# A change to a kernel

A Trainium2 kernel in raw Bass. Each change is traced through the code before it is run; then its result is given, and at the end why.

## The inputs

From the reference program:

~~~python
D_MODEL = 1024
BATCH = 1
SEQ = 2048
DEPTH = 1
MIX_WIDTH = D_MODEL
GROUP_WIDTH = MIX_WIDTH // 4
ATTN_HEADS = 4
ATTN_QK_DIM = GROUP_WIDTH // ATTN_HEADS // 2
ATTN_V_DIM = 2 * ATTN_QK_DIM
Q_BLOCK = 128
CONF_KERNEL = 31
SHORT_KERNEL = 3
POOL_WINDOWS = (2, 4, 8, 16)
POOL_GROUPS = len(POOL_WINDOWS)
POOL_GROUP_DIM = GROUP_WIDTH // POOL_GROUPS
D_FF = 4 * D_MODEL
EPS = 1e-6
N_MOD = 6
A_QK = ATTN_HEADS * 2 * ATTN_QK_DIM
A_V = ATTN_HEADS * ATTN_V_DIM
B_IN = 2 * GROUP_WIDTH
C_IN = 3 * GROUP_WIDTH
D_IN = GROUP_WIDTH
IN_WIDTH = 2 * A_QK + A_V + B_IN + C_IN + D_IN
IN_SPLITS = (A_QK, 2 * A_QK, 2 * A_QK + A_V, 2 * A_QK + A_V + B_IN, 2 * A_QK + A_V + B_IN + C_IN)
kernel_name = 'hybrid_parallel_headgroup_adaln_trunk'
_drawn_inputs = setup_inputs
def setup_inputs(seed: int = 0) -> dict:
    key = jax.random.key(seed)
    ks = jax.random.split(key, 24)
    f32 = jnp.float32
    nrm = lambda k, shape, sd: jax.random.normal(k, shape, f32) * sd
    L = DEPTH
    return {
        'x': nrm(ks[0], (BATCH, SEQ, D_MODEL), 1.0),
        'c': nrm(ks[1], (BATCH, D_MODEL), 1.0),
        'w_ada': nrm(ks[2], (L, D_MODEL, N_MOD * D_MODEL), D_MODEL ** -0.5),
        'b_ada': nrm(ks[3], (L, N_MOD * D_MODEL), 0.02),
        'norm1_g': 1.0 + nrm(ks[4], (L, D_MODEL), 0.02),
        'norm2_g': 1.0 + nrm(ks[5], (L, D_MODEL), 0.02),
        'w_in': nrm(ks[6], (L, D_MODEL, IN_WIDTH), D_MODEL ** -0.5),
        'w_out': nrm(ks[7], (L, MIX_WIDTH, D_MODEL), MIX_WIDTH ** -0.5),
        'q_norm_g': 1.0 + nrm(ks[8], (L, ATTN_QK_DIM), 0.02),
        'k_norm_g': 1.0 + nrm(ks[9], (L, ATTN_QK_DIM), 0.02),
        'lam_params': nrm(ks[10], (L, 4, ATTN_QK_DIM), 0.1),
        'attn_sub_g': 1.0 + nrm(ks[11], (L, ATTN_V_DIM), 0.02),
        'conf_dw_w': nrm(ks[12], (L, CONF_KERNEL, GROUP_WIDTH), CONF_KERNEL ** -0.5),
        'conf_dw_b': nrm(ks[13], (L, GROUP_WIDTH), 0.02),
        'conf_ln_g': 1.0 + nrm(ks[14], (L, GROUP_WIDTH), 0.02),
        'conf_ln_b': nrm(ks[15], (L, GROUP_WIDTH), 0.02),
        'short_conv_w': nrm(ks[16], (L, SHORT_KERNEL, GROUP_WIDTH), SHORT_KERNEL ** -0.5),
        'pool_w': nrm(ks[17], (L, POOL_GROUPS, POOL_GROUP_DIM, POOL_GROUP_DIM), POOL_GROUP_DIM ** -0.5),
        'pool_scale': 1.0 + nrm(ks[18], (L, GROUP_WIDTH), 0.1),
        'w_ff1': nrm(ks[19], (L, D_MODEL, D_FF), D_MODEL ** -0.5),
        'w_ff2': nrm(ks[20], (L, D_FF, D_MODEL), D_FF ** -0.5),
    }
def setup_inputs(seed=0):
    import zlib
    import numpy as np
    out = dict(_drawn_inputs(seed))
    spreads = {}
    factors = {'norm1_g': 3.268,
     'norm2_g': 14.17,
     'q_norm_g': 23.894,
     'k_norm_g': 22.683,
     'lam_params': 8.0,
     'attn_sub_g': 64.0,
     'conf_dw_b': 64.0,
     'conf_ln_g': 64.0,
     'conf_ln_b': 64.0,
     'pool_scale': 8.0}
    for name, (base, spread) in spreads.items():
        noise = np.random.default_rng([zlib.crc32(name.encode()), seed]).standard_normal(out[name].shape)
        drawn = base * np.exp(spread * noise) if base else spread * noise
        out[name] = __import__('jax').numpy.asarray(drawn.astype(out[name].dtype))
    for name, factor in factors.items():
        out[name] = (out[name] * factor).astype(out[name].dtype)
    return out
~~~

## The kernel

This version passes the check below. Parts that the changes do not touch are left out, as marked.

~~~python
from contextlib import ExitStack
import concourse.bass as bass
from concourse import mybir
F32 = mybir.dt.float32
F32R = mybir.dt.float32r
ALU = mybir.AluOpType
ACT = mybir.ActivationFunctionType
AX = mybir.AxisListType
P = 128
SEQ = 2048
D = 1024
DC = D // P
NT = SEQ // P
HALF = SEQ // 2
HT = HALF // P
BLK = 512
NB = HALF // BLK
GW = 256
GC = GW // P
# ... lines 20 to 27 left out
POOL_HALO = 16
NEG = -1.0e30
Q0, K0, V0, VAL0, GATE0, BG0, CG0, XC0, UD0 = range(0, 9 * GW, GW)
ITEMS = [("q", Q0), ("k", K0), ("v", V0), ("gate", GATE0), ("val", VAL0), ("ud", UD0),
         ("cg", CG0), ("xc", XC0), ("bg", BG0)]
NI = len(ITEMS)
ITEM = DC * GW
KC_OUT = 4
FG = D_FF // GW
C_ITEMS = KC_OUT + 2 * FG
BROADCASTS = 8
R_C, R_B, R_N1, R_N2 = 0, 8, 56, 64
R_DWB, R_LNG, R_LNB, R_PSC, R_END1 = 72, 74, 76, 78, 80
R_DWW, R_SW, R_END2 = 0, 62, 68
def projections():
# ... lines 43 to 56 stand in the diff
STEPS = UNITS + 7
def att_stage(u, k):
    for j in range(NT // 4):
        if u == 4 * HEADS * (j + 1) + 3 + ((0, 1, 3, 6, 7) if j < NT // 4 - 1 else (0, 0, 1, 2, 3))[k]:
            return j
    return None
def fills_of(u):
    out = [("stack", u // HEADS + 1, u % HEADS)] if u // HEADS + 1 < NT else []
    out += [("ln", 1, s) for s in (0, 1) if u == LN_STEP + 2 * s]
    return out + [("att", j, f) for j in range(NT // 4) for f in range(GC) if att_stage(u, 3 + f) == j]
FILLS = [("stack", 0, f) for f in range(4)] + [x for u in range(STEPS) for x in fills_of(u)]
# ... lines 68 to 70 left out
def splits_at(u):
    return [(n, a) for n in range(1, NT) for a in range(2) if u == max(0, 4 * n - 6 + 2 * a)]
# ... lines 73 to 78 left out
def running(counts):
    out = [0]
    for n in counts:
        out.append(out[-1] + n)
# ... lines 83 to 85 left out
def trunk(nc, x, c, w_ada, b_ada, norm1_g, norm2_g, w_in, w_out, q_norm_g, k_norm_g, lam_params,
# ... lines 87 to 89 left out
    with ctx:
        KB = 1024
        base = 16512
        def sb(name, kb, shape, dt=F32):
            return nc.alloc_sbuf_tensor_at("sb_" + name, shape, dt, offset=base + int(kb * KB))
# ... lines 95 to 110 left out
        gain1 = sb("gain1", 5.1875, [P, DC])
        shift1 = sb("shift1", 5.25, [P, DC])
# ... lines 113 to 121 left out
        h_hi = sb("h_hi", 14, [P, DC, HALF], F32R)
        h_lo = sb("h_lo", 46, [P, DC, HALF], F32R)
# ... lines 124 to 126 left out
        gated = sb("gated", 126, [P, GC, HALF])
        acc = sb("acc", 134, [P, GC, HALF])
        h_tmp = sb("h_tmp", 150, [P, DC, P])
        conf = sb("conf", 154, [P, GC, TAPS - 1 + HALF])
# ... lines 131 to 137 stand in the diff
        ln_rs = [sb(f"ln_rs{h}", k, [P, BLK]) for h, k in enumerate((176.5, 148))]
        stage = [sb(f"stage{s}", 179 + 2 * s, [P, BLK]) for s in range(2)]
        ud = sb("ud", 183, [P, GC, POOL_HALO + BLK])
        win_a = sb("win_a", 187.25, [P, POOL_HALO + BLK])
# ... lines 142 to 151 left out
        att = sb("att", 150, [P, NT, GW])
        v_sb = sb("v_sb", 166, [P, NT, GW])
# ... lines 154 to 164 left out
        u_hi = sb("u_hi", 182, [P, 2, HALF], F32R)
        u_lo = sb("u_lo", 190, [P, 2, HALF], F32R)
# ... lines 167 to 186 left out
        x_ld = [sem(f"x_ld{s}") for s in range(2)]
# ... lines 188 to 192 left out
        proj_ready = sem("proj_ready")
        qsq_ready, qss_ready, qrms_ready, qn_ready = [sem(n) for n in (
            "qsq_ready", "qss_ready", "qrms_ready", "qn_ready")]
        qkv_st = [sem(f"qkv_st{s}") for s in range(2)]
        v_ready, gated_ready, conf_ready, conv_ready, prod_ready, short_ready = [sem(n) for n in (
            "v_ready", "gated_ready", "conf_ready", "conv_ready", "prod_ready", "short_ready")]
        lnd_ready, lnsq_ready, lnsd_ready, lnz_ready, lny_ready, lnsig_ready, lnout_ready = [sem(n) for n in (
            "lnd_ready", "lnsq_ready", "lnsd_ready", "lnz_ready", "lny_ready", "lnsig_ready", "lnout_ready")]
# ... lines 201 to 218 left out
        OUTS = projections()
        OUT_NO = {o: n for n, o in enumerate(OUTS)}
        def bank(o):
            return psum[:, 2 + o % RING, :]
        def chan_no(h, cc, b):
            return (h * NB + b) * GC + cc
        def prob(u, m, c0, n):
            s = u % 3
            if u // HEADS < NT // 2:
                return scores[s][:, 0, m * HALF + c0:m * HALF + c0 + n]
# ... lines 229 to 235 left out
        def ln_bank(h, b, s):
            return psum[:, 7, :] if (h, b) == (1, 1) else bank(OUT_NO["ln", h, b, s])
        def ln_summed(h, b, s):
            return (x_fill, FILL_NO["ln", 1, s] + 1) if (h, b) == (1, 1) else (proj_ready, OUT_NO["ln", h, b, s] + 1)
        def ln_read(h, b, s):
            if (h, b) == (1, 1):
                return x_read, FILL_NO["ln", 1, s] + 1
            return (lnsd_ready if s else lnd_ready), h * NB + b + 1
        def released(o):
            kind, h, a, b = OUTS[o]
            if kind == "qk":
                return qn_ready, h * HT + a + 1
            if kind == "v":
                return v_ready, h * HT // 2 + a // 2 + 1
            if kind == "ln":
                return ln_read(h, a, b)
            n = chan_no(h, a, b)
            if kind in ("gate", "cg"):
                return gated_ready, n + h * NB * GC + (NB * GC if kind == "cg" else 0) + 1
            return {"ud": ud_ready, "pool": poolout_ready, "val": conf_ready, "xc": prod_ready,
                    "bg": short_ready}[kind], n + 1
# ... lines 257 to 265 left out
        def used(w):
            h, i = divmod(w, NI)
            if i < 3:
                last = ("v", h, HT - 2, 0) if i == 2 else ("qk", h, HT - 1, 0)
            else:
                last = (ITEMS[i][0], h, GC - 1, NB - 1)
            return proj_ready, OUT_NO[last] + 1
# ... lines 273 to 284 left out
        def stores_of_stage(n, short):
            return (2 * NB * GC * (n // (NB * GC)) + NB * GC * short + n % (NB * GC)) // 2
# ... lines 287 to 298 left out
        def wo_loaded(hc, i):
            if hc == 0 and i < 3:
                return (wx_ld[i - 1], 16) if i else (w_ld, (2 * NI + 1) * 16)
            return loaded(2 * NI + hc * C_ITEMS + i)
# ... lines 303 to 310 left out
        def _(sp):
# ... lines 312 to 330 left out
            def load_w_in(w):
                if w:
                    raw_free(w)
                c0 = ITEMS[w % NI][1]
                sp.dma_start(by_k8(w_raw[:, :]), w_in_v[:, :, c0:c0 + GW]).then_inc(w_ld, 16)
            for k in range(DC):
# ... lines 337 to 339 left out
                if k in (4, 5):
                    sp.dma_start(x_in[k - 4][:, :], x_v[:, k - 4, :]).then_inc(x_ld[k - 4], 16)
# ... lines 342 to 345 left out
            def load_x(n):
                if n >= 2:
                    sp.wait_ge(xt_ready, n - 1)
                sp.dma_start(x_in[n % 2][:, :], x_v[:, n, :]).then_inc(x_ld[n % 2], 16)
# ... lines 350 to 361 left out
            def store_qk(n):
                sp.wait_ge(qk_ready, n + 1)
                s = slot_of_qk(n)
                sp.dma_start(qkv_v[:, n, 0:2 * GW], qkv_out[s][:, :]).then_inc(qkv_st[s], 16)
            def store_v(h, t):
                s = slot_of_v(h, t)
# ... lines 368 to 375 stand in the diff
                        sp.wait_ge(ready, n + 1)
                        sp.dma_start(mix_v[:, chunk + cc, t0:t0 + BLK], stage[n % 2][:, :]).then_inc(stage_st[n % 2], 16)
            def store_ln(h, b):
                blk = slice(b * BLK, (b + 1) * BLK)
                sp.wait_ge(lnout_ready, GC * (NB * h + b + 1))
                sp.dma_start(mix_v[:, 2:4, h * HALF + b * BLK:h * HALF + (b + 1) * BLK], acc[:, :, blk]).then_inc(ln_st[b], 16)
# ... lines 382 to 390 left out
            load_w_in(1)
            for h in range(2):
                w0 = h * NI
                for t in range(HT):
# ... lines 395 to 402 stand in the diff
                        load_w_in(w0 + 3)
                    if t % 2 == 0:
                        load_ada(h, t // 2)
                store_turn(h * HT + HT - 2)
# ... lines 407 to 419 left out
                load_bias(h)
                load_w_in(w0 + 8)
                if h == 0:
                    load_w_in(NI)
# ... lines 424 to 429 stand in the diff
                    sp.wait_ge(ada_used, 2 * DC)
                    load_qk(0)
                    load_qk(1)
                store_mixer(h, 4, short_ready)
            store_ln(1, 0)
            for s in range(2):
                sp.wait_ge(stage_st[s], 16 * 4 * NB * GC // 2)
            sp.wait_ge(proj_ready, len(OUTS))
            sp.wait_ge(mod2_ready, 2)
            sp.wait_ge(h_ready, NT)
            def load_w_out(hc, i):
                w = 2 * NI + hc * C_ITEMS + i
# ... lines 442 to 450 left out
            for i in range(2, NT):
# ... lines 452 to 462 left out
            for j in range(NT // 4 - 1):
# ... lines 464 to 473 left out
            store_att(NT // 4 - 1)
            load_w_out(0, 3)
            for hc in range(2):
                w0 = 2 * NI + hc * C_ITEMS
# ... lines 478 to 513 left out
            sp.wait_ge(out_st, 16 * NT)
        @block.gpsimd
        def _(pool):
# ... lines 517 to 525 left out
            link(pool.memset(h_tmp[:, 0, :], 0.0))
            pool.affine_select(out=h_tmp[:, 0, :], in_=h_tmp[:, 0, :], compare_op=ALU.is_ge, fill=NEG,
# ... lines 528 to 539 left out
            def windows(n, cc):
# ... lines 541 to 544 left out
                u = ud[:, cc, :]
# ... lines 546 to 552 left out
            def ln_out(h, b):
                for cc in range(GC):
                    pool.wait_ge(lnsig_ready, chan_no(h, cc, b) + 1)
                    y = acc[:, cc, b * BLK:(b + 1) * BLK]
                    pool.tensor_tensor(out=y, in0=y, in1=ln_sig[h][cc][:, :], op=ALU.mult).then_inc(lnout_ready, 1)
            def modulation(h, k):
                if k:
                    pool.wait_ge(ada_scaled, 2 * (h * (DC - 1) + k))
                    if k == 1:
                        pool.wait_ge(ada_used, h * DC + 1)
                    for n, acc_k in enumerate(mod_sums(h)):
                        last = pool.tensor_tensor(out=acc_k, in0=acc_k, in1=ada[:, n * D:(n + 1) * D], op=ALU.add)
                    last.then_inc(ada_used, 1)
                    pool.wait_ge(ada_used, h * DC + k + 1)
            for h in range(2):
                for t in range(HT):
                    norm_gain(h * HT + t)
# ... lines 570 to 578 stand in the diff
                modulation(h, 7)
                if h:
                    pool.wait_ge(mod2_mm, 3)
                for b in range(NB):
                    for cc in range(GC):
# ... lines 584 to 592 left out
            for u in range(STEPS):
# ... lines 594 to 598 left out
                if j is not None and j < NT // 4 - 1:
# ... lines 600 to 609 left out
        def _(act):
            A = nc.scalar.activation
            def w_head(w, s, ready, before, raw=w_raw):
                act.wait_ge(*ready)
                if before is not None:
                    act.wait_ge(*before)
                A(w_hi[s][:, :], raw[:, :], ACT.Copy).then_inc(whi_ready, 1)
            def w_in_head(w):
                w_head(w, w % 3, (w_ld, 16 * (w + 1)), used(w - 3) if w >= 3 else None)
            def rms_root(n):
                act.wait_ge(ms_ready, n + 1)
                A(stat[:, 4 * (n % 2) + 3:4 * (n % 2) + 4], stat[:, 4 * (n % 2) + 2:4 * (n % 2) + 3],
                  ACT.Sqrt, bias=eps_col).then_inc(rms_ready, 1)
            def modulate(n, tmp, gain, shift):
                act.wait_ge(xt_ready, n + 1)
                if n:
                    act.wait_ge(h_ready, n)
                for k in range(DC):
                    last = A(tmp[:, k, :], ps_t[:, k, :], ACT.Identity, scale=gain[:, k:k + 1], bias=shift[:, k:k + 1])
                last.then_inc(hmod_ready, 1)
            def h_head(n, tmp):
                act.wait_ge(hmod_ready, n + 1)
                t = n % HT
                A(h_hi[:, :, t * P:(t + 1) * P], tmp[:, :, :], ACT.Copy).then_inc(hhi_ready, 1)
            act.wait_ge(const_ready, 1)
            A(ident_r[:, :], ident[:, :], ACT.Copy)
            A(mask_r[:, :], h_tmp[:, 0, :], ACT.Copy).then_inc(act_chain, 1)
# ... lines 637 to 640 left out
            A(silu_c[:, :], col1[:, R_C:R_B], ACT.Sigmoid).then_inc(sigc_ready, 1)
# ... lines 642 to 644 left out
            rms_root(0)
            rms_root(1)
            w_in_head(0)
            w_in_head(1)
            act.wait_ge(mod1_ready, 1)
            modulate(0, h_tmp, gain1, shift1)
            h_head(0, h_tmp)
            def qk_square(n):
                o = OUT_NO["qk", n // HT, n % HT, 0]
                act.wait_ge(proj_ready, o + 1)
# ... lines 655 to 661 left out
            def ln_square(h, b):
                act.wait_ge(*ln_read(h, b, 0))
                if h or b:
                    act.wait_ge(lnout_ready, GC * (h * NB + b))
                A(ln_sq[h][:, :, :], acc[:, :, b * BLK:(b + 1) * BLK], ACT.Square).then_inc(lnsq_ready, 1)
            def ln_root(h, b):
                act.wait_ge(*ln_summed(h, b, 1))
                A(ln_rs[h][:, :], ln_bank(h, b, 1), ACT.Sqrt, bias=eps_col).then_inc(ln_read(h, b, 1)[0], 1)
            def ln_silu(h, b):
                m, blk = h * NB + b, slice(b * BLK, (b + 1) * BLK)
                act.wait_ge(lnz_ready, m + 1)
                for cc in range(GC):
                    y, n = acc[:, cc, blk], GC * m + cc
                    A(y, y, ACT.Identity, scale=col1[:, R_LNG + cc:R_LNG + cc + 1],
                      bias=col1[:, R_LNB + cc:R_LNB + cc + 1]).then_inc(lny_ready, 1)
                for cc in range(GC):
                    act.wait_ge(lny_ready, GC * m + cc + 1)
                    A(ln_sig[h][cc][:, :], acc[:, cc, blk], ACT.Sigmoid).then_inc(lnsig_ready, 1)
            def each_block(kind, h, evacuate, middle=lambda: None):
                for b in range(NB):
                    if b:
                        middle()
                    for cc in range(GC):
                        o = OUT_NO[kind, h, cc, b]
                        act.wait_ge(proj_ready, o + 1)
                        evacuate(o, cc, b, chan_no(h, cc, b))
            def to_ud(o, cc, b, n):
                if n >= GC:
                    act.wait_ge(halo_saved, n - GC + 1)
                A(ud[:, cc, POOL_HALO:], bank(o), ACT.Copy).then_inc(ud_ready, 1)
            def to_gated(func):
                def evacuate(o, cc, b, n):
                    A(gated[:, cc, b * BLK:(b + 1) * BLK], bank(o), func).then_inc(gated_ready, 1)
                return evacuate
# ... lines 696 to 699 left out
            def scale_ada(h, k):
                act.wait_ge(ada_ld, 32 * (h * DC + k + 1))
                if h and k == 0:
                    act.wait_ge(mod2_ready, 1)
                    act.wait_ge(halo_saved, NB * GC)
                for n, acc_k in enumerate(mod_sums(h)):
                    w = ada[:, n * D:(n + 1) * D]
                    ins = A(w if k else acc_k, w, ACT.Copy, scale=silu_c[:, k:k + 1])
                    if k:
                        ins.then_inc(ada_scaled, 1)
                if k == 0:
                    ins.then_inc(ada_used, 1)
            def copy_v(h, t):
                o, s = OUT_NO["v", h, t, 0], slot_of_v(h, t)
                act.wait_ge(proj_ready, o + 1)
                if stores_before_v(h, t):
                    act.wait_ge(qkv_st[s], 16 * stores_before_v(h, t))
                A(qkv_out[s][:, :], bank(o), ACT.Copy).then_inc(v_ready, 1)
            for h in range(2):
# ... lines 719 to 729 stand in the diff
                        copy_v(h, t - 2)
                    if t == 0:
                        w_in_head(w0 + 2)
                    if t == HT - 1:
# ... lines 734 to 756 stand in the diff
                    ln_root(0, 1)
                    ln_silu(0, 1)
                scale_ada(h, 7)
                w_in_head(w0 + 7)
                each_block("ud", h, to_ud)
                w_in_head(w0 + 8)
                act.wait_ge(conf_ready, NB * GC * (h + 1))
                each_block("cg", h, to_gated(ACT.Copy))
                each_block("pool", h, to_pool_stage)
# ... lines 766 to 774 stand in the diff
                    ln_silu(1, 0)
            def split_head(n, a):
                hi, lo = heads_tails(a)
                if a == 0:
# ... lines 779 to 783 left out
            def read_fill(x):
                kind, i, f = FILLS[x]
                if kind == "ln":
                    if f:
                        ln_root(1, 1)
                    return
                act.wait_ge(x_fill, x + 1)
                if kind == "stack":
# ... lines 792 to 814 left out
            def wo_head(hc, i, before):
                w_head(2 * NI + hc * C_ITEMS + i, wo_slot(hc, i), wo_loaded(hc, i), before, wo_raw(hc, i))
# ... lines 817 to 823 left out
            act.wait_ge(proj_ready, len(OUTS))
            for x in range(4):
                read_fill(x)
            for u in range(STEPS):
                for n, a in splits_at(u):
                    split_head(n, a)
                if u == LN_STEP + 1:
                    ln_square(1, 1)
                if u == LN_STEP + 4:
                    ln_silu(1, 1)
# ... lines 834 to 849 left out
            for hc in range(2):
                w0 = 2 * NI + hc * C_ITEMS
# ... lines 852 to 864 left out
                for t in range(HT):
                    n = NT + n0 + t
                    if 2 <= t + 1 < HT:
                        mix_head(n0 + t + 1)
                    if t:
                        modulate(n - 1, h_tmp2, gain2, shift2)
                        h_head(n - 1, h_tmp2)
                    if t + 1 < HT:
                        rms_root(n)
# ... lines 874 to 883 left out
                rms_root(NT + n0 + HT - 1)
                modulate(NT + n0 + HT - 1, h_tmp2, gain2, shift2)
                h_head(NT + n0 + HT - 1, h_tmp2)
                ff2_head(0, 0, True)
                act.wait_ge(h_ready, NT + n0 + HT)
# ... lines 889 to 925 left out
                before = (ff1_mm, 4 * FG - 4), (ff2_mm, 16 * FG - 16)
                group(FG - 1, 1, ahead=(lambda: hc or wo_head(1, 0, before[0]), lambda: hc or wo_head(1, 1, before[1])))
        @block.vector
        def _(dve):
# ... lines 930 to 937 left out
            def mean_square(n, src):
                s = 4 * (n % 2)
                V.bn_stats(bn[:, 0, :], src[:, 0:BLK])
                link(V.bn_stats(bn[:, 1, :], src[:, BLK:D]))
                link(V.bn_aggr(stat[:, s:s + 2], bn[:, :, :].rearrange("p a b -> p (a b)")))
                V.scalar_tensor_tensor(out=stat[:, s + 2:s + 3], in0=stat[:, s:s + 1], scalar=stat[:, s:s + 1],
                                       in1=stat[:, s + 1:s + 2], op0=ALU.mult, op1=ALU.add).then_inc(ms_ready, 1)
            def normalise(n, src, dst):
                s = 4 * (n % 2)
                dve.wait_ge(rms_ready, n + 1)
                link(V.reciprocal(stat[:, 8:9], stat[:, s + 3:s + 4]))
                V.tensor_scalar(dst, src, stat[:, 8:9], None, ALU.mult).then_inc(xn_ready, 1)
            def h_tail(n, tmp):
                t = n % HT
                dve.wait_ge(hhi_ready, n + 1)
                tok = slice(t * P, (t + 1) * P)
                V.tensor_tensor(out=h_lo[:, :, tok], in0=tmp[:, :, :], in1=f32(h_hi[:, :, tok]),
                                op=ALU.subtract).then_inc(h_ready, 1)
# ... lines 956 to 965 left out
            def columns(rows, n, tmp):
                blocks = tmp.rearrange("p (m c) -> p m c", c=P)
                link(V.tensor_tensor(out=blocks, in0=rows.rearrange("p a n -> p (a n)").rearrange("p (m c) -> p m c", c=P),
                                     in1=ident[:, :].rearrange("p (o c) -> p o c", o=1).to_broadcast([P, n, P]), op=ALU.mult))
                link(V.tensor_reduce(out=diag_sum[:, 0:n], in_=blocks, axis=AX.X, op=ALU.add))
# ... lines 971 to 988 left out
            for n in range(2):
                dve.wait_ge(x_ld[n], 16)
                mean_square(n, x_in[n])
                normalise(n, x_in[n][:, :], x_in[n][:, :])
# ... lines 993 to 995 left out
            V.tensor_tensor(out=shift1[:, :], in0=diag_sum[:, 0:DC], in1=col1[:, R_B:R_B + 8], op=ALU.add)
            link(V.tensor_tensor(out=gain1[:, :], in0=diag_sum[:, DC:2 * DC], in1=col1[:, R_B + 8:R_B + 16], op=ALU.add))
            V.scalar_tensor_tensor(out=gain1[:, :], in0=gain1[:, :], scalar=1.0, in1=col1[:, R_N1:R_N2],
                                   op0=ALU.add, op1=ALU.mult).then_inc(mod1_ready, 1)
            V.memset(conf[:, :, 0:TAPS - 1], 0.0)
            V.memset(ud[:, :, 0:POOL_HALO], 0.0)
            link(V.memset(halo2[:, :, :], 0.0))
            h_tail(0, h_tmp)
# ... lines 1004 to 1008 left out
            def qk_normalise(n):
# ... lines 1010 to 1012 left out
                if stores_before_qk(n):
                    dve.wait_ge(qkv_st[s], 16 * stores_before_qk(n))
                r = small[:, 64:80].rearrange("p (a o) -> p a o", o=1).to_broadcast([P, 2 * MAPS, QKD])
                V.tensor_tensor(out=qkv_out[s][:, :].rearrange("p (a d) -> p a d", d=QKD),
                                in0=bank(OUT_NO["qk", n // HT, n % HT, 0]).rearrange("p (a d) -> p a d", d=QKD),
                                in1=r, op=ALU.mult).then_inc(qn_ready, 1)
            def conv_taps(h):
                for b in range(NB):
                    marks = []
                    dve.wait_ge(conf_ready, NB * GC * h + GC * (b + 1))
                    for j in range(TAPS):
                        for cc in range(GC):
# ... lines 1025 to 1035 left out
                            else:
                                marks.append(mark(ins))
                            yield
                dve.wait_ge(conv_ready, NB * (h + 1))
                link(V.tensor_copy(conf[:, :, 0:TAPS - 1], conf[:, :, HALF:HALF + TAPS - 1]))
            def pump(taps, n):
                for _ in range(n):
                    next(taps, None)
            def ln_sub(h, b):
                blk, mean = slice(b * BLK, (b + 1) * BLK), ln_bank(h, b, 0)
                dve.wait_ge(*ln_summed(h, b, 0))
                V.tensor_tensor(out=acc[:, 0, blk], in0=acc[:, 0, blk], in1=mean, op=ALU.subtract)
                V.tensor_tensor(out=acc[:, 1, blk], in0=acc[:, 1, blk], in1=mean,
                                op=ALU.subtract).then_inc(ln_read(h, b, 0)[0], 1)
            def ln_scale(h, b):
                blk, rs = slice(b * BLK, (b + 1) * BLK), ln_rs[h][:, :]
                dve.wait_ge(*ln_read(h, b, 1))
                link(V.reciprocal(rs, rs))
                V.tensor_tensor(out=acc[:, 0, blk], in0=acc[:, 0, blk], in1=rs, op=ALU.mult)
                V.tensor_tensor(out=acc[:, 1, blk], in0=acc[:, 1, blk], in1=rs, op=ALU.mult).then_inc(lnz_ready, 1)
            def pooled(h, cc, b):
                n = chan_no(h, cc, b)
                dve.wait_ge(win_ready, n + 1)
                y = pool_in[:, cc, b * BLK:(b + 1) * BLK]
                first = POOL_HALO if h == b == 0 else 0
                for part, win in ((slice(0, 64), win_a), (slice(64, P), win_b)):
                    if first:
                        link(V.tensor_tensor(out=win[part, POOL_HALO:2 * POOL_HALO], in0=win[part, POOL_HALO:2 * POOL_HALO],
                                             in1=inv_first[part, cc, :], op=ALU.mult))
                        V.tensor_tensor(out=y[part, 0:first], in0=win[part, POOL_HALO:2 * POOL_HALO],
                                        in1=ud[part, cc, POOL_HALO:2 * POOL_HALO], op=ALU.subtract)
                    last = V.scalar_tensor_tensor(out=y[part, first:BLK], in0=win[part, POOL_HALO + first:],
                                                  scalar=inv_win[part, cc:cc + 1], in1=ud[part, cc, POOL_HALO + first:],
# ... lines 1069 to 1071 left out
                V.tensor_copy(ud[:, cc, 0:POOL_HALO], ud[:, cc, BLK:BLK + POOL_HALO]).then_inc(halo_saved, 1)
            def in_prod(h, cc, b):
                o = OUT_NO["xc", h, cc, b]
                dve.wait_ge(proj_ready, o + 1)
                dve.wait_ge(gated_ready, (2 * h + 1) * NB * GC + GC * b + cc + 1)
                V.tensor_tensor(out=prod[:, cc, STAPS - 1 + b * BLK:STAPS - 1 + (b + 1) * BLK], in0=bank(o),
                                in1=gated[:, cc, b * BLK:(b + 1) * BLK], op=ALU.mult).then_inc(prod_ready, 1)
            def short(h, cc, b):
# ... lines 1080 to 1089 left out
                o = OUT_NO["bg", h, cc, b]
                dve.wait_ge(proj_ready, o + 1)
                V.tensor_tensor(out=y, in0=y, in1=bank(o), op=ALU.mult).then_inc(short_ready, 1)
            def read_norm_vector(h):
                dve.wait_ge(mod2_mm, 2 * h + 1)
                columns(psum[:, 0:2, :], DC, h_tmp[:, :, :].rearrange("p k t -> p (k t)"))
                r = R_B + (3 + h) * DC
                vector = V.scalar_tensor_tensor(out=(gain2 if h else shift2)[:, :], in0=diag_sum[:, 0:DC], scalar=float(GW),
                                                in1=col1[:, r:r + DC], op0=ALU.mult, op1=ALU.add)
                if h:
                    link(vector)
                    vector = V.scalar_tensor_tensor(out=gain2[:, :], in0=gain2[:, :], scalar=1.0, in1=col1[:, R_N2:R_DWB],
                                                    op0=ALU.add, op1=ALU.mult)
                vector.then_inc(norm_read, 1)
            def read_gate(h):
                dve.wait_ge(mod2_mm, 2 * h + 2)
# ... lines 1106 to 1143 stand in the diff
                    dve.wait_ge(proj_ready, o + 1)
                    dve.wait_ge(gated_ready, 2 * h * NB * GC + GC * b + cc + 1)
                    V.tensor_tensor(out=conf[:, cc, TAPS - 1 + b * BLK:TAPS - 1 + (b + 1) * BLK], in0=bank(o),
                                    in1=gated[:, cc, blk], op=ALU.mult).then_inc(conf_ready, 1)
                    if (cc, b) == (GC - 1, 0):
# ... lines 1149 to 1172 stand in the diff
                for cc, b in blocks:
# ... lines 1174 to 1185 stand in the diff
                i, s = u // HEADS, u % 3
                nch = len(sc_chunks(i))
                if u >= 3:
                    dve.wait_ge(at_mm, AT_NO[u - 2])
# ... lines 1190 to 1219 left out
            def wo_tail(hc, i):
                w_tail(2 * NI + hc * C_ITEMS + i, wo_slot(hc, i), wo_raw(hc, i))
            for u in range(STEPS):
                if u == NT // 2 * HEADS:
                    for b in range(NB):
# ... lines 1225 to 1231 left out
                pump(taps, 4 if u < 6 else 9 * TAPS)
                if u == LN_STEP:
                    ln_sub(1, 1)
                if u == LN_STEP + 3:
                    ln_scale(1, 1)
# ... lines 1237 to 1242 left out
                if j is not None:
                    dve.wait_ge(arms_ready, j + 1)
                    V.reciprocal(ams[:, 32:48], ams[:, 16:32]).then_inc(arcp_ready, 1)
                    if j == NT // 4 - 1:
# ... lines 1247 to 1255 left out
            for hc in range(2):
                w0 = 2 * NI + hc * C_ITEMS
# ... lines 1258 to 1261 left out
                for t in range(HT):
# ... lines 1263 to 1266 left out
                    for cb in range(2):
# ... lines 1268 to 1274 left out
                        if t and cb == 0:
                            h_tail(NT + n - 1, h_tmp2)
                    if t == HT - 1:
                        w_tail(w0 + KC_OUT, 0)
                    mean_square(NT + n, x_new[:, t, :])
                    if t:
                        dve.wait_ge(xt_ready, NT + n)
                    normalise(NT + n, x_new[:, t, :], xn2[:, :])
# ... lines 1283 to 1289 left out
                h_tail(NT + n0 + HT - 1, h_tmp2)
# ... lines 1291 to 1346 left out
        def _(pe):
# ... lines 1348 to 1355 left out
            def transposes(n, src):
                pe.wait_ge(xn_ready, n + 1)
                if n:
                    pe.wait_ge(hmod_ready, n)
                for k in range(DC):
                    ins = nc.tensor.transpose(ps_t[:, k, :], src[:, k * P:(k + 1) * P], ident[:, :])
                ins.then_inc(xt_ready, 1)
# ... lines 1363 to 1374 left out
            transposes(0, x_in[0])
            def free(o):
                if o >= RING:
                    pe.wait_ge(*released(o - RING))
            def item_ready(w):
                pe.wait_ge(wlo_ready, w + 1)
            def w8(w, part):
                return by_k8(part[w % 3][:, :])
            def project_rows(h, t, w, dst):
# ... lines 1384 to 1398 stand in the diff
                        ins = mm3(bank(o), [(wh[:, k, col], wl[:, k, col], h_hi[:, k, tok], h_lo[:, k, tok])
                                            for k in range(DC)])
                        ins.then_inc(proj_ready, 1)
            def modulation(h, s):
                if s:
                    pe.wait_ge(norm_read, h + 1)
                else:
                    pe.wait_ge(ada_used, (h + 1) * DC)
                for n in range(2):
                    ins = M(psum[:, n, :], ones_mean[:, :], mod_sums(h)[1 - s][:, n * BLK:(n + 1) * BLK], start=True, stop=True)
                ins.then_inc(mod2_mm, 1)
            def ln_sum(h, b, s):
                if s:
                    pe.wait_ge(lnsq_ready, h * NB + b + 1)
                else:
                    pe.wait_ge(conv_ready, h * NB + b + 1)
                for cc in range(GC):
# ... lines 1416 to 1439 stand in the diff
                    item_ready(w0)
                    project_rows(h, t, w0, bank(o)[:, 0:GW])
                    item_ready(w0 + 1)
                    project_rows(h, t, w0 + 1, bank(o)[:, GW:2 * GW]).then_inc(proj_ready, 1)
                    if t == 1:
                        item_ready(w0 + 2)
                    if t in (1, HT - 1):
                        project_v(h, t - 1)
                    if t and t != HT - 2:
                        ins = project_v(h, t)
# ... lines 1450 to 1458 stand in the diff
                        free(o)
                        pe.wait_ge(pool_y, chan_no(h, cc, b) + 1)
                        if h == 0 and b == 0 and cc == 0:
# ... lines 1462 to 1469 stand in the diff
            def fill(x):
                kind, i, f = FILLS[x]
                if x:
                    pe.wait_ge(x_read, x)
                if kind == "ln":
                    ln_sum(1, 1, f).then_inc(x_fill, 1)
                    return
                if kind == "stack":
# ... lines 1478 to 1558 left out
            for hc in range(2):
                w0 = 2 * NI + hc * C_ITEMS
                n0 = hc * HT
                for t in range(HT):
                    n, tok = n0 + t, slice(t * P, (t + 1) * P)
                    pe.wait_ge(mix_ready, n + 1)
                    for cb in range(2):
                        if cb and t:
                            transposes(NT + n - 1, xn2)
# ... lines 1568 to 1583 left out
                def group(g, q, first=False):
# ... lines 1585 to 1587 left out
                    for b in range(NB):
                        for j in range(2):
                            f = 2 * b + j
                            if first and f == 1:
                                transposes(NT + n0 + HT - 1, xn2)
                            if not (first and b == 0):
                                pe.wait_ge(relu_ready, 4 * g + (4 * FG * hc + f - 1))
                            if first:
                                pe.wait_ge(h_ready, NT + n0 + 4 * (b + 1))
# ... lines 1597 to 1623 left out
def kernel(**inputs):
# ... lines 1625 to 1629 left out
    for name in INPUTS:
        a = np.ascontiguousarray(inputs[name])
        arrays["in_" + name] = a
        args.append(nc.dram_tensor("in_" + name, a.shape, mybir.dt.from_np(a.dtype), kind="ExternalInput").ap())
    out = nc.dram_tensor("out", (1, SEQ, D), F32, kind="ExternalOutput").ap()
# ... lines 1635 to 1637 left out
~~~

## The check

Each version is built for the chip and then run in the instruction-level simulator with its race detector on. The run must end, and the outputs must be finite and agree with the reference within bounds. A version can fail by a data race, a semaphore race, a deadlock, NaN or inf, wrong values, a read of memory that it has not written, or a refusal by the build. The simulator fills memory that was never written with NaN and refuses most reads of bytes that still belong to an earlier tile.

## Change 1, to the kernel above

~~~diff
--- before.py
+++ after.py
@@ -43,14 +43,17 @@
     out = []
     for h in range(2):
         for t in range(0, HT, 2):
+            if h and t in LN_ROWS:
+                out.append(("ln",) + LN_ROWS[t])
             out += [("qk", h, t, 0), ("qk", h, t + 1, 0), ("v", h, t, 0)]
-        for kind in ("gate", "val", "ud", "cg", "pool", "xc", "bg"):
+        for kind in ("gate", "val", "ud", "cg", "xc", "pool", "bg"):
             for b in range(NB):
-                if h and kind in LN_AT:
-                    out.append(("ln",) + LN_AT[kind] + (b,))
+                if h and (kind, b) in LN_COLS:
+                    out.append(("ln",) + LN_COLS[kind, b])
                 out += [(kind, h, c, b) for c in range(GC)]
     return out
-LN_AT = {"gate": (0, 0), "val": (0, 1), "bg": (1, 0)}
+LN_ROWS = {2: (0, 0, 0), 4: (0, 0, 1)}
+LN_COLS = {("gate", 1): (0, 1, 0), ("val", 1): (0, 1, 1), ("bg", 0): (1, 0, 0), ("bg", 1): (1, 0, 1)}
 UNITS = NT * HEADS
 RING = 6
 LN_STEP = 7
@@ -131,7 +134,7 @@
         halo2 = sb("halo2", 162.25, [P, GC, 2])
         x_in = [sb(f"x_in{s}", 162.5 + 4 * s, [P, D]) for s in range(2)]
         prod = sb("prod", 170.5, [P, GC, 2 + HALF])
-        pool_in = sb("pool_in", 170.5, [P, GC, HALF])
+        pool_in = sb("pool_in", 199.75, [P, GC, HALF])
         ln_sq = [sb(f"ln_sq{h}", k, [P, GC, BLK]) for h, k in enumerate((170.5, 142))]
         ln_sig = [[sb(f"ln_sig{h}{cc}", k, [P, BLK]) for cc, k in enumerate(ks)]
                   for h, ks in enumerate(((174.5, 170.5), (146, 142)))]
@@ -368,8 +371,8 @@
                 sp.wait_ge(v_ready, h * HT // 2 + t // 2 + 1)
                 sp.dma_start(qkv_v[:, h * HT + t:h * HT + t + 2, 2 * GW:3 * GW],
                              qkv_out[s][:, :].rearrange("p (t d) -> p t d", t=2)).then_inc(qkv_st[s], 16)
-            def store_mixer(h, chunk, ready):
-                for b in range(NB):
+            def store_mixer(h, chunk, ready, blocks=range(NB)):
+                for b in blocks:
                     for cc in range(GC):
                         n = chan_no(h, cc, b)
                         t0 = h * HALF + b * BLK
@@ -395,8 +398,8 @@
                     n = h * HT + t
                     if t == 0:
                         load_w_in(w0 + 2)
-                    if n + 2 < NT:
-                        load_x(n + 2)
+                    if n + 2 + h < NT:
+                        load_x(n + 2 + h)
                     if t >= 2:
                         store_turn(n - 2)
                     if t == 2:
@@ -424,6 +427,7 @@
                 store_mixer(h, 6, poolout_ready)
                 if h == 0:
                     load_w_in(NI + 1)
+                    load_x(HT + 2)
                 if h:
                     for s in range(2):
                         sp.wait_ge(qkv_st[s], 16 * (NT + NT // 2) // 2)
@@ -570,9 +574,9 @@
                     if t % 2 == 0:
                         modulation(h, t // 2)
                 modulation(h, 4)
-                modulation(h, 5)
                 if h:
                     ln_out(0, 0)
+                modulation(h, 5)
                 modulation(h, 6)
                 if h:
                     ln_out(0, 1)
@@ -719,11 +723,11 @@
                 w0 = h * NI
                 for t in range(HT):
                     n = h * HT + t
-                    if t + 1 < HT:
-                        modulate(n + 1, h_tmp, gain1, shift1)
-                        h_head(n + 1, h_tmp)
-                    if n + 2 < NT:
-                        rms_root(n + 2)
+                    if n + 2 + h < NT:
+                        rms_root(n + 2 + h)
+                    if t + 1 + h < HT:
+                        modulate(n + 1 + h, h_tmp, gain1, shift1)
+                        h_head(n + 1 + h, h_tmp)
                     if t:
                         qk_square(n - 1)
                     if t >= 2 and t % 2 == 0:
@@ -734,23 +738,21 @@
                         w_in_head(w0 + 3)
                     if t % 2:
                         scale_ada(h, t // 2)
+                    if h and t == 2:
+                        ln_square(0, 0)
+                    if h and t == 4:
+                        ln_root(0, 0)
                 qk_square(h * HT + HT - 1)
                 copy_v(h, HT - 2)
                 w_in_head(w0 + 4)
-                if h:
-                    ln_square(0, 0)
                 w_in_head(w0 + 5)
                 scale_ada(h, 4)
                 if h:
                     act.wait_ge(prod_ready, NB * GC * h)
-                def middle():
-                    scale_ada(h, 5)
-                    if h:
-                        ln_root(0, 0)
-                each_block("gate", h, to_gated(ACT.Sigmoid), middle)
+                    ln_silu(0, 0)
+                each_block("gate", h, to_gated(ACT.Sigmoid), lambda: scale_ada(h, 5))
                 w_in_head(w0 + 6)
                 if h:
-                    ln_silu(0, 0)
                     ln_square(0, 1)
                 scale_ada(h, 6)
                 if h:
@@ -766,9 +768,13 @@
                 if h == 0:
                     w_in_head(NI)
                     w_in_head(NI + 1)
-                    modulate(HT, h_tmp, gain1, shift1)
-                    act.wait_ge(*used(NI - 1))
-                    h_head(HT, h_tmp)
+                    for n in (HT, HT + 1):
+                        modulate(n, h_tmp, gain1, shift1)
+                        if n == HT:
+                            act.wait_ge(proj_ready, OUT_NO["bg", 0, GC - 1, 0] + 1)
+                        h_head(n, h_tmp)
+                        if n == HT:
+                            rms_root(HT + 2)
                 else:
                     ln_square(1, 0)
                     ln_root(1, 0)
@@ -1106,38 +1112,42 @@
                 dve.wait_ge(bias_ld, 16 * (h + 1))
                 V.scalar_tensor_tensor(out=gate_row[:, h, :], in0=psum[:, 0:2, :].rearrange("p a n -> p (a n)"),
                                        scalar=float(GW), in1=ada[:, 0:D], op0=ALU.mult, op1=ALU.add).then_inc(mod2_ready, 1)
+            def load_squares(n):
+                dve.wait_ge(x_ld[n % 2], 16 * (n // 2 + 1))
+                mean_square(n, x_in[n % 2])
+            def scale_rows(n):
+                normalise(n, x_in[n % 2][:, :], x_in[n % 2][:, :])
             taps = iter(())
             blocks = [(cc, b) for b in range(NB) for cc in range(GC)]
             for h in range(2):
                 w0 = h * NI
                 for t in range(HT):
                     n = h * HT + t
-                    if n + 2 < NT:
-                        dve.wait_ge(x_ld[n % 2], 16 * ((n + 2) // 2 + 1))
-                        mean_square(n + 2, x_in[n % 2])
-                    if t + 1 < HT:
-                        h_tail(n + 1, h_tmp)
-                    if n + 2 < NT:
-                        normalise(n + 2, x_in[n % 2][:, :], x_in[n % 2][:, :])
+                    if n + 2 + h < NT:
+                        load_squares(n + 2 + h)
+                        scale_rows(n + 2 + h)
+                    if t + 1 + h < HT:
+                        h_tail(n + 1 + h, h_tmp)
                     if t:
                         qk_sums(n - 1)
                         qk_normalise(n - 1)
                     if t == 0:
                         w_in_tail(w0 + 2)
-                    pump(taps, 4)
+                    if h and t == 2:
+                        ln_sub(0, 0)
+                    if h and t == 5:
+                        ln_scale(0, 0)
+                    else:
+                        pump(taps, 4)
                 w_in_tail(w0 + 3)
                 qk_sums(h * HT + HT - 1)
                 qk_normalise(h * HT + HT - 1)
                 w_in_tail(w0 + 4)
                 pump(taps, 9 * TAPS)
-                if h:
-                    ln_sub(0, 0)
                 w_in_tail(w0 + 5)
                 if h:
-                    ln_scale(0, 0)
+                    ln_sub(0, 1)
                 w_in_tail(w0 + 6)
-                if h:
-                    ln_sub(0, 1)
                 for cc, b in blocks:
                     blk = slice(b * BLK, (b + 1) * BLK)
                     o = OUT_NO["val", h, cc, b]
@@ -1149,24 +1159,27 @@
                         taps = conv_taps(h)
                     if b or cc == GC - 1:
                         pump(taps, 6)
-                    if h and (cc, b) == (GC - 1, 0):
+                    if h and (cc, b) == (0, 1):
                         ln_scale(0, 1)
                 w_in_tail(w0 + 7)
-                pump(taps, 16)
-                read_norm_vector(h)
+                for q in range(2):
+                    dve.wait_ge(qkv_st[q], 16 * (h + 1) * (HT + HT // 2) // 2)
                 for cc, b in blocks:
                     if (cc, b) == (0, 1):
                         w_in_tail(w0 + 8)
+                    pump(taps, 6)
                     pooled(h, cc, b)
-                    pump(taps, 4)
-                read_gate(h)
-                dve.wait_ge(proj_ready, OUT_NO["pool", h, GC - 1, NB - 1] + 1)
+                pump(taps, 8)
+                read_norm_vector(h)
+                if h:
+                    dve.wait_ge(lnout_ready, NB * GC)
                 link(V.tensor_copy(prod[:, :, 0:STAPS - 1], halo2[:, :, :]))
                 for cc, b in blocks:
                     in_prod(h, cc, b)
                     if h == 0 and cc == b == 0:
                         w_in_tail(NI)
-                    pump(taps, 7)
+                    pump(taps, 8)
+                read_gate(h)
                 dve.wait_ge(prod_ready, NB * GC * (h + 1))
                 if h:
                     ln_sub(1, 0)
@@ -1174,12 +1187,17 @@
                     short(h, cc, b)
                     if h == 0 and cc == b == 0:
                         w_in_tail(NI + 1)
-                    if h or (cc, b) != blocks[-1]:
+                    if h or b == 0:
                         pump(taps, 3)
                     if h and (cc, b) == (GC - 1, 0):
                         ln_scale(1, 0)
+                    if h == 0 and (cc, b) == (GC - 1, 0):
+                        h_tail(HT, h_tmp)
+                        load_squares(HT + 2)
+                    if h == 0 and (cc, b) == (0, 1):
+                        h_tail(HT + 1, h_tmp)
+                        scale_rows(HT + 2)
                 if h == 0:
-                    h_tail(HT, h_tmp)
                     link(V.tensor_copy(halo2[:, :, :], prod[:, :, HALF:HALF + STAPS - 1]))
             dve.wait_ge(proj_ready, len(OUTS))
             def read_scores(u):
@@ -1384,15 +1402,15 @@
                 tok = slice(t * P, (t + 1) * P)
                 wh, wl = w8(w, w_hi), w8(w, w_lo)
                 return mm3(dst, [(h_hi[:, k, tok], h_lo[:, k, tok], wh[:, k, :], wl[:, k, :]) for k in range(DC)])
-            def project_cols(kind, h, w, middle=lambda: None):
-                layer_norm(kind, h, 0)
+            def project_cols(kind, h, w, before={}):
                 item_ready(w)
                 wh, wl = w8(w, w_hi), w8(w, w_lo)
                 for b in range(NB):
-                    if b:
-                        middle()
-                        layer_norm(kind, h, 1)
+                    if h and (kind, b) in LN_COLS:
+                        layer_norm(*LN_COLS[kind, b])
                     for cc in range(GC):
+                        if (cc, b) in before:
+                            before[cc, b]()
                         o = OUT_NO[kind, h, cc, b]
                         free(o)
                         col, tok = slice(cc * P, (cc + 1) * P), slice(b * BLK, (b + 1) * BLK)
@@ -1416,24 +1434,25 @@
                     src = ln_sq[h][:, cc, :] if s else acc[:, cc, b * BLK:(b + 1) * BLK]
                     ins = M(ln_bank(h, b, s), ones_mean[:, :], src, start=(cc == 0), stop=(cc == GC - 1))
                 return ins
-            def layer_norm(kind, h, s):
-                if h and kind in LN_AT:
-                    free(OUT_NO[("ln",) + LN_AT[kind] + (s,)])
-                    ln_sum(*LN_AT[kind], s).then_inc(proj_ready, 1)
+            def layer_norm(h, b, s):
+                free(OUT_NO["ln", h, b, s])
+                ln_sum(h, b, s).then_inc(proj_ready, 1)
             def project_v(h, t):
                 o = OUT_NO["v", h, t // 2 * 2, 0]
                 if t % 2 == 0:
                     free(o)
                 return project_rows(h, t, h * NI + 2, bank(o)[:, t % 2 * GW:(t % 2 + 1) * GW])
-            def next_tile():
+            def next_tile(n):
                 pe.wait_ge(mod2_ready, 1)
-                transposes(HT, x_in[HT % 2])
+                transposes(n, x_in[n % 2])
             for h in range(2):
                 w0 = h * NI
                 for t in range(HT):
                     n = h * HT + t
-                    if t + 1 < HT:
-                        transposes(n + 1, x_in[(n + 1) % 2])
+                    if t + 1 + h < HT:
+                        transposes(n + 1 + h, x_in[(n + 1 + h) % 2])
+                    if h and t in LN_ROWS:
+                        layer_norm(*LN_ROWS[t])
                     o = OUT_NO["qk", h, t, 0]
                     pe.wait_ge(h_ready, n + 1)
                     free(o)
@@ -1450,9 +1469,10 @@
                         if t % 2:
                             ins.then_inc(proj_ready, 1)
                 for i, kind in enumerate(("gate", "val", "ud", "cg")):
-                    project_cols(kind, h, w0 + 3 + i, (lambda: modulation(h, 1)) if kind == "cg" else (lambda: None))
-                    if kind == "ud":
-                        modulation(h, 0)
+                    project_cols(kind, h, w0 + 3 + i)
+                modulation(h, 0)
+                project_cols("xc", h, w0 + 7)
+                modulation(h, 1)
                 for b in range(NB):
                     for cc in range(GC):
                         o = OUT_NO["pool", h, cc, b]
@@ -1462,8 +1482,8 @@
                             pe.wait_ge(bc_ld, 16 * BROADCASTS)
                         M(bank(o), pool_blk[:, cc, :], pool_in[:, cc, b * BLK:(b + 1) * BLK],
                           start=True, stop=True).then_inc(proj_ready, 1)
-                project_cols("xc", h, w0 + 7)
-                project_cols("bg", h, w0 + 8, (lambda: None) if h else next_tile)
+                project_cols("bg", h, w0 + 8, {} if h else {
+                    (0, 1): lambda: next_tile(HT), (1, 1): lambda: next_tile(HT + 1)})
             pe.wait_ge(*released(max(o for o in range(len(OUTS)) if o % RING == 5)))
             pe.wait_ge(mod2_ready, 2)
             pe.wait_ge(hmod_ready, NT)
~~~

### Trace

1. The hunks, in order.
 - `projections`: `xc` moves ahead of `pool`. The layer-norm sums of half 0 move to `LN_ROWS` (t=2 and t=4 of half 1) and `LN_COLS`.
 - `pool_in` moves from 170.5 to 199.75.
 - `store_mixer` gains an unused default argument. SP prefetches x one tile further in half 1, with `load_x(HT + 2)` at the end of half 0.
 - Pool: `ln_out(0, 0)` precedes `modulation(h, 5)`.
 - ACT: `rms_root` goes first, modulation runs a tile ahead in half 1, and the layer-norm pieces move.
 - DVE: the same lookahead; new waits on `qkv_st` and `lnout_ready`; the wait on the last `pool` output goes; pump counts change.
 - PE: `layer_norm(h, b, s)`, `xc` before `pool`, both modulations after `cg`, and two `next_tile` calls inside `bg`.

2. Numbering. Half 0 gives qk/v 0-11, gate 12-15, val 16-19, ud 20-23, cg 24-27, xc 28-31, pool 32-35, bg 36-39. Half 1 gives qk0,qk1,v0 = 40-42, ln(0,0,0)=43, then 44-46, ln(0,0,1)=47, then 48-53, gate 54,55, ln(0,1,0)=56, gate 57,58, val 59,60, ln(0,1,1)=61, val 62,63, ud 64-67, cg 68-71, xc 72-75, pool 76-79, ln(1,0,0)=80, bg 81,82, ln(1,0,1)=83, bg 84,85. Does PE emit `proj_ready` in this order? At t=2 it runs `layer_norm` before the qk projection; v increments only on odd t, after that t's qk; and `project_cols` runs the sum before the block. The orders match, with 86 outputs.

3. Space. `pool_in` is 2*1024*4 = 8192 B. Its start is 16512 + 204544 = 221056 and its end 229248, against 229376 for 224 KiB per partition, the trn2 figure in the Trainium skill's SBUF page. It fits by 128 B.

4. Who else owns 199.75 to 207.75? The declarations there are left out. The new `qkv_st[q]` waits of 16*(h+1)*12/2, 96 then 192, imply the `qkv_out` slots. 192 equals SP's printed final count per slot. The even split at the half rests on the hidden slot functions. In the other direction, half 1 writes `qkv_out` from t=1 on: `qk_normalise(8)` follows DVE's waits on bg 39, which PE completes after pool 35, and ACT's `copy_v` follows its own pool evacuations. Both are ordered.

5. With the pool wait gone, can `prod` still be hit? `pool_in` no longer shares 170.5. `ln_sq0`, `ln_sig0` and `ln_rs0` do. In half 1 `ln_square(0, 0)` waits for `lnd_ready` 1, which DVE raises at t=2 after the last `short` and the linked copy to `halo2`. Before `prod` is rewritten, `lnout_ready` reaches 4, so both `ln_sig0` reads are over, and the PE sums precede those. Closed.

6. First trips of the early layer norm. At t=2 PE needs `transposes(12)`: `xn_ready` 13 from DVE's t=1 `scale_rows(12)`, and `hmod_ready` 12 from ACT's t=1 `modulate(11)`. Tile 12's load waits for `xt_ready` 11, given by `transposes(10)` at t=0. ln 43 frees on output 37, `short_ready` 2. `conv_ready` 1 needs 62 yields; half 0 pumps 18+24+8+32+6 = 88. At t=4 ln 47 frees on qk 41, and `lnsq_ready` 1 came from ACT's t=2. ACT's `ln_root` then lets DVE's t=5 `ln_scale` run. No cycle.

7. End of half 0. PE emits bg 36, 37 around `next_tile(8)`: is that call before block 1? The key is (cc,b) = (0,1), so it follows 37. ACT waits for output 37 before `h_head(8)`. Tiles 8 and 9 cover tokens 0-255, inside finished block 0; tiles 10 and 11 also stay within it. Tile 12 enters block 1 only behind `xt_ready` 13, after bg on PE, whose matmuls the Trainium skill's TensorE page says complete in program order. DVE's `load_squares(10)` waits for SP's `load_x(10)`, which needs `xt_ready` 9, already given. ACT does `rms_root(10)`, then `modulate(9)` on `xt_ready` 10. `transposes(9)` needs `hmod_ready` 9. DVE's `h_tail(9)` and `scale_rows(10)` follow. This closes.

8. x slots and counts. Half 0 loads tiles 2 to 9, then 10; half 1 loads 11 to 15. `load_squares(11)` waits for 96 on slot 1: tiles 1,3,5,7,9,11, six loads. Tile 15 is read at t=4. `modulate` still waits for `h_ready` n, so `h_tmp` holds one tile.

9. Does `modulation(h, 0)` after `cg` deadlock the Pool engine's `pool.wait_ge(mod2_mm, 3)`? cg 70 and 71 need `ud_ready` 5 and 6. The to_ud evacuations n=4,5 wait for `halo_saved` 3 and 4, both given in half 0. PE therefore reaches the modulation without the windows. Afterwards xc 72, 73 need ud n=6,7, supplied by `pooled`. xc 74, 75 need the cg evacuations, and none of those needs `norm_read`.

10. `modulation(h, 1)` waits for `norm_read`, set after `pooled`. Pool outputs 78, 79 then free on `prod_ready`, which DVE raises before `read_gate`. In half 0 the transposes into banks 0,1 wait for `mod2_ready`. SP's `load_bias` wait is left out, so a cycle through it cannot be tested.

11. Remaining sums. `ln_sub(0, 1)` needs ln 56, after gate 55 and a fully pumped conv. ln 61 needs `lnsq_ready` 2, whose ACT step waits for `lnout_ready` 2; Pool's `ln_out(0, 0)` waits only for `ln_silu(0, 0)`, which ACT issues before gate. `ln_scale(0, 1)` follows val 62, and ln 61 precedes it. ln 80 needs `conv_ready` 3: 82 yields before `ln_sub(1, 0)`. ln 83 frees on pool 77, and `ln_scale(1, 0)` stands after bg 82, with no dependence back on DVE.

12. `h_tmp` in `read_norm_vector(1)`: the last `h_tail(15)` is at t=5 on the same queue. `taps` in half 1 are drained before the next generator starts.

13. Weighing. The riskiest new access is `pool_in` over the staging slots, closed by the two `qkv_st` waits and, the other way, by the bg and pool `proj_ready` waits. Hidden neighbours at 199.75 and the SP order remain as residual risk. The printed lines show no fault, so a pass is forecast.

Verdict before the run: it passes the check (chance of passing: 82 in 100).

### Result

The version deadlocked.

~~~text
DeadlockException: Deadlock detected!
simulate(): machine quiescent with 20 timeline(s) still parked — deadlock:
  core 0 I-1257: parked on SemWait { wait: SyncWait { sync_type: semaphore, id: 139, ant_name: Some("proj_ready"), wait_mode: sem_ge_imm, wait_value: Some(36), wait_reg: None }, receive_overhead_ns: 4 }
  core 0 I-287: parked on SemWait { wait: SyncWait { sync_type: semaphore, id: 163, ant_name: Some("poolout_ready"), wait_mode: sem_ge_imm, wait_value: Some(4), wait_reg: None }, receive_overhead_ns: 0 }
  core 0 I-3685: parked on SemWait { wait: SyncWait { sync_type: semaphore, id: 137, ant_name: Some("whi_ready"), wait_mode: sem_ge_imm, wait_value: Some(10), wait_reg: None }, receive_overhead_ns: 7 }
  core 0 I-806: parked on SemWait { wait: SyncWait { sync_type: semaphore, id: 143, ant_name: Some("qn_ready"), wait_mode: sem_ge_imm, wait_value: Some(9), wait_reg: None }, receive_overhead_ns: 35 }
[cut]
~~~

## Trying a fix

The cut message prints four waits. `whi_ready` 10 is DVE's in `w_in_tail(NI)`, issued right after the first `in_prod` of half 0. ACT raises that count in `w_in_head(NI)`, after `each_block("pool", h, to_pool_stage)`, and is parked there on `proj_ready` 36, the pool output 35. With `xc` ahead of `pool`, output 35 frees on output 29, an `xc` block, so PE needs `prod_ready` 2. DVE has raised only 1: DVE, ACT and PE wait in a ring. SP's `poolout_ready` 4 follows; `qn_ready` 9 is likely the Pool engine waiting in half 1. The reorder in `projections` sets it off; trace step 10 missed the tail inside the loop. The repair must let DVE raise `prod_ready` 2 before that tail. Moving the tail behind the last `in_prod` keeps the new order. `w_in_tail(NI + 1)` already stands after all products.

~~~diff
--- before.py
+++ after.py
@@ -1177,5 +1177,5 @@
                 for cc, b in blocks:
                     in_prod(h, cc, b)
-                    if h == 0 and cc == b == 0:
+                    if h == 0 and (cc, b) == blocks[-1]:
                         w_in_tail(NI)
                     pump(taps, 8)
~~~

DVE now raises `prod_ready` 4 before it waits for `whi_ready` 10, so PE can finish outputs 34 and 35, ACT can evacuate them and then split items `NI` and `NI + 1`. SP's load of `NI` stands before its pool stores, and the tail still comes before `short`. No count or address changes. The risk left is a second fault that the deadlock hid in half 1: the early layer norm, or `pool_in` beside neighbours whose declarations are left out. Chance of passing: 80 in 100.

The patched version passed the check.

The pass confirms that the ring is gone and that no second fault showed in the simulator; the patched version was not run on a chip. The patch cures the fault by moving one DVE call: that tail now runs after the last three products on DVE's queue and not before them. "The repair must let DVE raise `prod_ready` 2 before that tail" is too strong: by the printed lines, queuing ACT's `w_in_head(NI)` between its cg and pool evacuations would also break the ring. The reading of `qn_ready` guesses at left-out lines.

## Why change 1 failed

The rule is in the code: each queue runs in order, and with `RING = 6` a bank frees only on the count of the reader of the output six places earlier. Before the change, the pool outputs of half 0 were 28 to 31 and freed on outputs 22 to 25, which are ud and cg, so ACT reached `w_in_head(NI)` without any `in_prod`.

A chip would hang too (not run): the semaphore waits are unsatisfiable.

The trace in hindsight. Step 10 went wrong. It says "Pool outputs 78, 79 then free on `prod_ready`, which DVE raises before `read_gate`". That holds for half 1, where DVE has only `pump(taps, 8)` and no weight tail between its four `in_prod` calls. The same dependence in half 0, pool 34 and 35 on xc 28 and 29, was never traced. There the printed lines `if h == 0 and cc == b == 0:` and `w_in_tail(NI)` stand between the first and second product. The half 0 check in that step covered only the transposes and SP's bias load.

Step 7, on the end of half 0, began at bg and took it that the pool and xc stages had been passed. Setting `w_in_tail(NI)` beside ACT's `w_in_head(NI)`, printed after `each_block("pool", h, to_pool_stage)`, would have found the cycle on paper.

The recounted numbers of steps 2, 3, 6 and 8 hold. Step 13 says that the printed lines show no fault, but the patched version moves only a printed tail and passes.

To carry over. When output groups that share a bank ring are reordered, recompute which reader frees each bank in every half. Then check that no wait queued ahead of that reader, such as a weight tail, needs a head queued behind the blocked output's evacuation.
